# A change to a kernel

A Trainium2 kernel in raw Bass. Each change is traced through the code before it is run; then its result is given, and at the end why.

## The inputs

From the reference program:

~~~python
D_MODEL = 1024
BATCH = 1
SEQ = 512
DEPTH = 1
CHUNK = 64
N_META = 16
N_HEADS = 8
HEAD_DIM = 64
V_HEAD_DIM = 2 * HEAD_DIM
ATT_QK = N_HEADS * 2 * HEAD_DIM
ATT_V = N_HEADS * V_HEAD_DIM
CONV_CH = D_MODEL
CONV_K = 31
D_FF = 2816
FFN_CONV_K = 3
QB = 128
NEG_INF = -1e30
IN_COLS = 2 * ATT_QK + ATT_V + 2 * CONV_CH + 2 * D_MODEL
DEPTH_2 = 2
EXPAND = 2
D_MIX = EXPAND * D_MODEL
D_CONV = D_MIX // 2
D_RET = D_MIX - D_CONV
CONV_GROUPS = 8
CONV_K_2 = 3
RET_HEADS = 8
RET_HEAD_DIM = D_RET // RET_HEADS
CHUNK_2 = 128
ROPE_BASE = 10000.0
NORM_EPS = 1e-6
IN_COLS_2 = 4 * D_CONV + 4 * D_RET
_drawn_inputs = setup_inputs
def setup_inputs(seed=0):
    out = dict(first_inputs(seed))
    for name, value in second_inputs(seed + 1).items():
        if name != "x":
            out[name + "_2"] = value
    return out
def setup_inputs(seed=0):
    import zlib
    import numpy as np
    out = dict(_drawn_inputs(seed))
    spreads = {}
    factors = {'conv_ln_b': 3.718}
    for name, (base, spread) in spreads.items():
        noise = np.random.default_rng([zlib.crc32(name.encode()), seed]).standard_normal(out[name].shape)
        drawn = base * np.exp(spread * noise) if base else spread * noise
        out[name] = __import__('jax').numpy.asarray(drawn.astype(out[name].dtype))
    for name, factor in factors.items():
        out[name] = (out[name] * factor).astype(out[name].dtype)
    return out
~~~

## The kernel

This version passes the check below. Parts that the changes do not touch are left out, as marked.

~~~python
import concourse.bass as bass
from concourse import mybir
from contextlib import ExitStack
P = 128
D = 1024
KT = D // P
SEQ = 512
META = 16
T1 = META + SEQ
ROW = 576
LOW = 256
HIGH = T1 - LOW
CW = 256
NQT = SEQ // P
HD = 64
CHUNK = 64
TAPS = 31
PAD = TAPS - 1
# ... lines 19 to 32 left out
B_GLU, B_ATT, B_CO, B_WO, B_FF, B_LAY = 0, 4, 14, 16, 18, 35
# ... lines 34 to 40 left out
C_V = 512
V_CB, V_LW, V_LB, V_MIX, V_FFN, V_PRE, V_ADD = [C_V + 8 * n for n in range(6)] + [C_V + 56]
# ... lines 43 to 52 left out
G_TAPS = 10
A_TAPS = TAPS - G_TAPS
def build(nc, io, out):
    fp32, f32r, i32 = mybir.dt.float32, mybir.dt.float32r, mybir.dt.int32
    ALU, ACT, AX = mybir.AluOpType, mybir.ActivationFunctionType, mybir.AxisListType
    ds = bass.ds
# ... lines 59 to 66 left out
    with ctx:
        def sb(name, shape, dt=fp32, at=None):
            return (at or ctx).enter_context(nc.sbuf_tensor(name, shape, dt))
        def sem(name):
            return ctx.enter_context(nc.semaphore(name))
# ... lines 72 to 75 left out
        par = sb("par", [P, 640])
# ... lines 77 to 79 left out
        sq = sb("sq", [P, 2, T1])
        nf = sb("nf", [P, 2, T1])
# ... lines 82 to 101 left out
        with area:
            n_hi = sb("n_hi", [P, KT, ROW], f32r, area)
            n_lo = sb("n_lo", [P, KT, ROW], f32r, area)
# ... lines 105 to 108 left out
            with ExitStack() as a:
                m_hi = sb("m_hi", [P, KT, ROW], f32r, a)
                m_lo = sb("m_lo", [P, KT, ROW], f32r, a)
                with ExitStack() as c:
# ... lines 113 to 117 left out
                with ExitStack() as c:
                    z = sb("z", [P, 4, FPAD + T1], fp32, c)
# ... lines 120 to 133 stand in the diff
            with ExitStack() as r:
                h2 = sb("h2", [P, KT, SEQ], fp32, r)
# ... lines 136 to 141 left out
            with ExitStack() as r:
# ... lines 143 to 151 left out
        with ExitStack() as c:
            ob = sb("ob", [P, KT, SEQ], fp32, c)
# ... lines 154 to 160 left out
        acc = [ctx.enter_context(nc.psum_tensor(f"acc{j}", [P, 2, 512], fp32)) for j in range(2)]
        sc = ctx.enter_context(nc.psum_tensor("sc", [P, 2, 512], fp32))
        tr = ctx.enter_context(nc.psum_tensor("tr", [P, 2, 512], fp32))
# ... lines 164 to 174 left out
        evac = [sem(f"evac{j}") for j in range(2)]
# ... lines 176 to 190 left out
        def _(sp):
            def load(j, b, src, first=False, kt=KT):
# ... lines 193 to 195 left out
                sp.dma_start(raw[j][:, 0:kt, :], src).then_inc(raw_full[j], 16)
# ... lines 197 to 252 left out
        def _(pool):
# ... lines 254 to 259 left out
            pool.memset(u[:, :, 0:PAD], 0.0).then_inc(s["pads_done"], 1)
# ... lines 261 to 282 left out
            pool.wait_ge(s["n_full"], KT)
            pool.memset(atm, 0.0).then_inc(s["vm_zero"], 1)
            with pool.Fori(0, 4) as i:
                power(i + ST_HEADS, 10)
                pool.wait_ge(s["conv"], i * (2 * A_TAPS) + (8 * G_TAPS + 2 * A_TAPS))
                for n in range(2):
                    pool.wait_ge(s["mean_all"], i * 2 + n + 1)
                    pool.tensor_tensor(ssum[:, :], ssum[:, :], y[:, ds(i * 2 + n, 1), :].rearrange("p o n -> p (o n)"),
                                       ALU.add).then_inc(s["mean_all"], 1)
            power(ST_LN, 5)
            power(ST_FFN, 5)
            pool.memset(z[:, :, 0:FPAD], 0.0).then_inc(s["pads_done"], 1)
            for half in range(2):
                for jj in range(2):
                    pool.wait_ge(evac[jj], 2 * B_LAY - 1 + 2 * half)
                pool.memset(h[:, half * 4:half * 4 + 4, META:], 0.0).then_inc(s["h_zero"], 1)
            with pool.Fori(0, LAYERS) as l:
                power(l * LAY_ST + ST_LAY, 4)
                power(l * LAY_ST + ST_LAY + 1, 4)
                pool.wait_ge(s["st_pow"], l * LAY_ST + ST_LAY + 2)
                for hh in range(2):
# ... lines 304 to 313 left out
        def _(pe):
            def tile(j, jj, f, b, x_hi_, x_lo_, width, kt=KT, k0=0, start=True, stop=True,
                     ready=None, part=None, bank=0, e=None):
                ks = range(kt) if part is None else part
                if ks[0] == 0:
                    if jj == 0:
                        pe.wait_ge(lo_full[j], b + 1)
                    if start and (not bank or e is not None):
                        pe.wait_ge(evac[jj], (f if e is None else e) + 1)
                pieces = [(bank, 0, width, 0)] if width <= 512 else [(0, 0, LOW, 512 - LOW), (1, LOW, HIGH, 0)]
                for k in ks:
                    if ready is not None:
                        pe.wait_ge(s[ready[0]], ready[1] + k + 1)
                    passes = ((w_hi, x_lo_), (w_hi, x_hi_), (w_lo, x_hi_))
                    for p, (w, x) in enumerate(passes):
                        for bank, c, n, at_ in pieces:
                            last = pe.matmul(acc[jj][:, bank, at_:at_ + n], w[j][:, k, jj * P:(jj + 1) * P],
                                             x[:, k0 + k, c:c + n],
                                             start=start and k == 0 and p == 0,
                                             stop=stop and k == kt - 1 and p == 2)
                return last
# ... lines 335 to 338 left out
            def chunk(j, b, f, x_hi_, x_lo_, width, kt=KT, ready=None, steps=None, e=None):
                for jj, ks in steps(kt) if steps else ((0, range(kt)), (1, range(kt))):
                    last = tile(j, jj, f, b, x_hi_, x_lo_, width, kt, ready=None if jj else ready, part=ks, e=e)
                    if ks[-1] == kt - 1:
                        last.then_inc(acc_full[jj], 1)
# ... lines 344 to 363 left out
            def late_sums(n, m):
# ... lines 365 to 367 left out
                pe.wait_ge(s["sq_full"], m)
# ... lines 369 to 406 left out
            with pe.Fori(0, 4) as i:
# ... lines 408 to 432 left out
                def scores(uu):
# ... lines 434 to 442 left out
                    if kind is None:
                        for m in range(2):
                            part = slice(m * HD, (m + 1) * HD)
                            pe.matmul(sc[:, m, CHUNK:CHUNK + META], qT[part, hh, META + 3 * P:T1],
                                      kT[part, hh, 512:T1], start=True, stop=True)
                    for m in range(2):
                        part = slice(m * HD, (m + 1) * HD)
# ... lines 450 to 471 left out
                def weigh(uu):
# ... lines 473 to 475 left out
                    if uu == 0:
                        pe.wait_ge(evac[0], f1 + 2)
                        pe.wait_ge(evac[1], f1 + 2)
# ... lines 479 to 521 left out
            def g_conv(a, b):
                for x in range(a, b):
                    j, jj, k = x // (2 * KT), x // KT % 2, x % KT
                    last = tile(j, jj, 2 * B_CO - 2 + j, B_CO - 1, n_hi, n_lo, T1, part=[k])
                    if k == KT - 1:
                        last.then_inc(acc_full[jj], 1)
# ... lines 528 to 534 left out
            for q in range(NQT + 1):
                dst = tr[:, 0, q * P:(q + 1) * P] if q < NQT else tr[:, 1, 0:META]
# ... lines 537 to 539 left out
            g_conv(2, 17)
            pe.wait_ge(s["ss_full"], KT)
            token_sums(ST_LN, [ssum], T1 - P)
            g_conv(17, 24)
            pe.wait_ge(s["mean_full"], 1)
            broadcast(ST_LN, [tr], 1)
# ... lines 546 to 561 stand in the diff
                            pe.wait_ge(s["ss_full"], 2 * KT)
# ... lines 563 to 569 stand in the diff
                    up_pair(i)
# ... lines 571 to 583 stand in the diff
            pe.wait_ge(s["pos_f"], 1)
            pe.matmul(sc[:, 0, 0:SEQ], ones[0:1, 0:1].to_broadcast([1, P]), sin[0:1, :], start=True,
# ... lines 586 to 588 left out
            with pe.Fori(0, LAYERS) as l:
                b_l = l * LAY_B + B_LAY
                f_l = l * LAY_F + 2 * B_LAY
                e_l = l * LAY_E + 2 * B_LAY
# ... lines 593 to 597 left out
                for jj in range(2):
                    pe.wait_ge(evac[jj], e_l + 1)
                for k in range(KT):
                    pe.wait_ge(s["nh_full"], l * KT + (2 * KT + k + 1))
                    for w, x in ((w_hi, s_hi), (w_lo, s_hi), (w_hi, s_lo)):
                        if x is s_lo:
                            pe.wait_ge(s["n_full"], l * KT + (2 * KT + k + 1))
# ... lines 605 to 610 left out
                tile(1, 1, f_l + 1, b_l, s_hi, s_lo, SEQ, bank=1).then_inc(acc_full[1], 1)
                def head_pair(i, first):
# ... lines 613 to 615 left out
                    for q in range(NQT):
                        jj = q // 2
                        if q % 2 == 0:
                            pe.wait_ge(evac[jj], e1 + 2)
# ... lines 620 to 691 left out
                with pe.Fori(0, 4) as i:
                    b1, f1, e1 = b_l + i + 16, f_l + i + 32, e_l + i + 24
                    for jj, ks in steps_last_late(KT):
                        last = tile(0, jj, f1, b1, x_hi, x_lo, SEQ, stop=False,
                                    ready=("c_done", l * 8) if jj == 0 else None, part=ks, e=e1)
                    last.then_inc(s["wo_half"], 1)
                    for jj in range(2):
                        tile(1, jj, f1, b1, x_hi, x_lo, SEQ, k0=8, start=False,
                             ready=("ret_done", l * 8) if jj == 0 else None).then_inc(acc_full[jj], 1)
# ... lines 701 to 711 left out
        def one(ap):
            return ap.rearrange("p o n -> p (o n)")
# ... lines 714 to 716 left out
        def _(act):
            def hi(j, b, wait):
# ... lines 719 to 721 left out
                act.activation(w_hi[j][:, :, :], raw[j][:, :, :], ACT.Copy).then_inc(hi_full[j], 1)
            def hi_for(j, b, f):
                hi(j, b, (acc_full[1], f - 1))
            def copy_tile(jj, f, dst, func=ACT.Copy, scale=1.0, src=None):
                act.wait_ge(acc_full[jj], f + 1)
                act.activation(dst, pair(acc[jj]) if src is None else src, func, scale=scale).then_inc(evac[jj], 1)
            def square(n, t, src, wait, j=None, width=T1, first=False):
# ... lines 729 to 731 left out
                act.activation(sq[:, t % 2 if j is None else j, 0:width], src, ACT.Square).then_inc(s["sq_full"], 1)
# ... lines 733 to 739 left out
            def round_n(idx, width):
                for t in range(KT):
                    act.wait_ge(s["nf_full"], idx + (t + 1))
                    act.activation(n_hi[:, t, 0:width], nf[:, t % 2, 0:width], ACT.Copy).then_inc(s["nh_full"], 1)
            for n, name in enumerate(("lambda_q1", "lambda_k1", "lambda_q2", "lambda_k2")):
                act.dma_start(lam4[:, n * HD:(n + 1) * HD], io[name]).then_inc(s["ld_small"], 16)
            for q in range(NQT + 1):
# ... lines 747 to 750 left out
                act.activation((sq, nf)[q % 2].rearrange("p a n -> p (a n)")[:, 0:KT * n].rearrange("p (t n) -> p t n", n=n),
                               h[:, :, c:c + n], ACT.Square).then_inc(s["xsq_full"], 1)
# ... lines 753 to 755 left out
            act.activation(rb[:, 0, 0:META], tr[:, 1, 0:META], ACT.Copy).then_inc(s["rb_full"], 1)
# ... lines 757 to 760 left out
            act.activation(w_hi[1][:, :, :], raw[1][:, :, :], ACT.Copy).then_inc(hi_full[1], 1)
# ... lines 762 to 774 left out
            def heads(i, last):
                b1 = i * 2 + B_ATT + 1
                f1 = i * 4 + 2 * B_ATT + 2
                unit0 = i * UNITS
# ... lines 779 to 785 stand in the diff
                    act.wait_ge(s["s_max"], unit0 + uu + 1)
# ... lines 787 to 799 stand in the diff
                    act.wait_ge(s["at_psum"], unit0 + uu + 1)
                    if kind is not None:
                        n = (kind + 1) * P
                        act.activation(at[:, 0:n], tr[:, 0, 0:n], ACT.Copy)
                    act.activation(atm[0:META, 0:m], meta_turned(uu)[:, 0:m], ACT.Copy).then_inc(s["at_full"], 1)
# ... lines 805 to 815 left out
                copy_tile(0, f1, v[:, :, :].rearrange("p (a q) n -> p a (q n)", a=2), src=acc[0][:, :, :])
                copy_tile(1, f1, vm[0:META, :], src=acc[1][0:META, 0, 0:CW])
                copy_at(0)
                copy_o(0)
                hi_for(0, b1 + 1, f1 + 2)
                def copy_next(jj):
                    if last:
                        copy_tile(jj, f1 + 2, ga[:, jj, :], ACT.Tanh, scale=0.5)
                    else:
# ... lines 825 to 834 stand in the diff
                    copy_o(uu - 1)
                    if uu == UNITS - 2:
                        copy_next(0)
                    if uu in (3, 5):
                        jj = (uu - 3) // 2
                        copy_tile(jj, f1 + 1, one(ga[:, ds(i * 2 + jj, 1), :]), ACT.Tanh, scale=0.5)
                    if uu == 6:
                        hi_for(1, b1 + 1, f1 + 3)
                copy_at(UNITS - 1)
# ... lines 844 to 848 left out
            def g_conv(j, f, t):
                for jj in range(2):
                    act.wait_ge(s["ya_full"], t + jj + 3)
                    copy_tile(jj, f, ga[:, t + jj, :], ACT.Tanh, scale=0.5)
            g_conv(1, 2 * B_CO - 3, 2)
            hi_for(1, B_CO - 1, 2 * B_CO - 1)
            act.wait_ge(s["mean_bc"], 1)
            act.activation(rb[:, 1, 0:SEQ], tr[:, 0, :], ACT.Copy)
            act.activation(rb[:, 1, SEQ:T1], tr[:, 1, 0:META], ACT.Copy).then_inc(s["mean_full"], 1)
            for t in range(KT):
                square(0, t, y[:, t, :], (s["xc_full"], t + 1), first=t < 2)
# ... lines 860 to 874 stand in the diff
                    hi_for(1 - j, i + B_CO + j, f + 1)
# ... lines 876 to 882 stand in the diff
                    hi_for(1 - j, b, f + 1)
# ... lines 884 to 890 stand in the diff
            act.dma_start(cos[0:1, :].bitcast(i32), io["positions_2"]).then_inc(s["ld_pos"], 16)
            def up(b0, f0, g0, n, first=False):
                def up_pair(i, stats=False):
                    f, tl = i * 2 + f0, i * 2 + g0
                    for j in range(2):
                        if stats and j == 0:
                            rstd(BC_FFN, [tr], 1)
                        hi_for(j, i + b0 + 1, f + j + 2)
                        for jj in range(2):
                            c = tl + (jj + j * FT)
                            act.wait_ge(evac[jj], f + j + 2)
                            act.activation(zy[:, 2 * j + jj, :], z[:, 2 * j + jj, FPAD:], ACT.Identity,
                                           scale=par[:, ds(c + (C_FW + 2 * 44), 1)],
                                           bias=par[:, ds(c + C_FB, 1)]).then_inc(s["zy0_full"], 1)
                        if j == 0:
                            for jj in range(2):
                                act.wait_ge(s["ff"], tl * 4 + 3 + jj)
# ... lines 908 to 914 stand in the diff
                with act.Fori(1 if first else 0, n) as i:
# ... lines 916 to 923 left out
            def hi_half(jj, b, f):
                act.wait_ge(raw_full[1], b * 16 + 16)
                act.wait_ge(acc_full[jj], f)
                act.activation(w_hi[1][:, :, jj * P:(jj + 1) * P], raw[1][:, :, jj * P:(jj + 1) * P],
                               ACT.Copy).then_inc(s["half_hi"] if jj == 0 else hi_full[1], 1)
            for i in range(2):
                for j in range(2):
                    b, f = B_LAY - 2 + i, 2 * (B_LAY - 2 + i) + j
# ... lines 932 to 937 left out
                    for jj in range(2):
                        t = i * 4 + 2 * j + jj
                        act.wait_ge(evac[jj], f + 2)
                        act.wait_ge(s["ss_full"], t + (2 * KT - 1))
                        act.activation(sq[:, jj, 0:SEQ], ob[:, t, :], ACT.Square).then_inc(s["sq_full"], 1)
                        if t >= KT - 2:
                            hi_half(jj, B_LAY, f + 1)
            for l in range(LAYERS):
                b_l = l * LAY_B + B_LAY
                f_l = l * LAY_F + 2 * B_LAY
                e_l = l * LAY_E + 2 * B_LAY
                for t in range(KT):
                    act.wait_ge(s["h_full"], l * KT + (t + 1))
                    act.activation(s_hi[:, t, :], h[:, t, META:], ACT.Copy,
                                   scale=par[:, ds(l * 8 + (V_PRE + t), 1)]).then_inc(s["nh_full"], 1)
                    act.activation(h2[:, t, :], h[:, t, META:], ACT.Square).then_inc(s["hsq"], 1)
                def head_pair(i, first):
# ... lines 955 to 968 left out
                    if first:
                        act.wait_ge(s["st_bc"], l * LAY_BC + BC_LAY + 2)
                        act.activation(rp[:, :], tr[:, 1, :], ACT.Copy).then_inc(s["rb_full"], 1)
# ... lines 972 to 974 left out
                    for jj in range(2):
                        act.wait_ge(evac[jj], e_l + i * 3 + 4)
                        act.activation(rk[:, jj, :], rk[:, jj, :], ACT.Silu).then_inc(s["z_silu"], 1)
                    hi_for(1, b1 + 2, f1 + 5)
                    for hh in range(2):
                        act.wait_ge(s["ret_full"], hd0 + hh + 1)
                        act.activation(one(x_hi[:, ds(i * 2 + 8 + hh, 1), :]), nf[:, hh, 0:SEQ],
                                       ACT.Copy).then_inc(s["reth_full"], 1)
# ... lines 983 to 985 left out
                with act.Fori(0, 4) as i:
# ... lines 987 to 989 left out
                    for jj in range(2):
                        act.wait_ge(evac_b[jj], l * 8 + i + 5)
                        act.activation(cy[:, jj, :], cp[:, jj, FPAD:], ACT.Copy,
                                       scale=par[:, ds(l * 24 + i * 2 + (C_C2 + 16 + jj), 1)]).then_inc(s["cy0_full"], 1)
                    hi_for(1, b1 + 1, f1 + 3)
                    hi_for(0, b1 + 2, f1 + 4)
                    for jj in range(2):
                        act.wait_ge(evac[jj], e_l + i * 3 + 16)
                        act.activation(cz[:, jj, :], cz[:, jj, :], ACT.Silu).then_inc(s["cz_silu"], 1)
                    hi_for(1, b1 + 2, f1 + 5)
                    for jj in range(2):
                        act.wait_ge(s["cm_full"], tc + jj + 1)
                        act.activation(one(x_hi[:, ds(i * 2 + jj, 1), :]), nf[:, jj, 0:SEQ],
                                       ACT.Copy).then_inc(s["ch_full"], 1)
                def project(i, nxt=True):
# ... lines 1005 to 1007 left out
                    for jj in range(2):
                        act.wait_ge(acc_full[jj], f1 + 1)
                        act.wait_ge(s["ss_full"], l * (KT - 1) + i * 2 + (3 * KT + jj - 2))
                        act.activation(sq[:, jj, 0:SEQ], acc[jj][:, 0, :], ACT.Square).then_inc(s["sq_full"], 1)
                        act.activation(one(ob[:, ds(i * 2 + jj, 1), :]), acc[jj][:, 0, :], ACT.Copy).then_inc(evac[jj], 1)
# ... lines 1013 to 1027 left out
        def _(dve):
# ... lines 1029 to 1061 left out
            def column(c):
                return par[:, ds(c, 1)] if not isinstance(c, int) else par[:, c:c + 1]
# ... lines 1064 to 1096 left out
                    dve.tensor_scalar(dst, src, w, par[:, ds(t + V_CB, 1)], ALU.mult, ALU.add).then_inc(s["conv"], 1)
# ... lines 1098 to 1134 left out
            for jj in range(2):
                dve.wait_ge(evac[jj], 2 * B_ATT + 1)
# ... lines 1137 to 1142 left out
            with dve.Fori(0, 4) as i:
# ... lines 1144 to 1148 left out
                taps = [0]
                def conv(n):
                    for m in range(taps[0], taps[0] + n):
                        tap(i * 2 + m % 2, A_TAPS - 1 - m // 2,
                            None if m < 2 else i * (2 * A_TAPS) + (8 * G_TAPS + m - 1))
                    taps[0] += n
# ... lines 1155 to 1160 left out
                for uu in range(UNITS):
# ... lines 1162 to 1182 left out
                    dve.wait_ge(s["e_full"], unit0 + uu + 1)
# ... lines 1184 to 1191 left out
                    dve.scalar_tensor_tensor(out=e[0:m, r, 0, 0:end], in0=e[0:m, r, 1, 0:end], scalar=er[0:m, r, 0:1],
                                             in1=e[0:m, r, 0, 0:end], op0=ALU.mult, op1=ALU.add).then_inc(s["a_full"], 1)
# ... lines 1194 to 1198 left out
                        lo(1, b1 + 1)
                for hh in range(2):
# ... lines 1201 to 1214 stand in the diff
                                  pw[0:META, 8:10].rearrange("p (h o) -> p h o", o=1).to_broadcast([META, 2, P]),
                                  ALU.mult).then_inc(s["o_scaled"], 1)
                for hh in range(2):
                    rows_h = o_rows[:, hh, 0:SEQ].rearrange("p (q n) -> p q n", n=P)
                    dve.tensor_tensor(rows_h, rows_h,
# ... lines 1220 to 1226 stand in the diff
                for hh in range(2):
                    o_t, g_t = one(oT[:, ds(i * 2 + hh, 1), :]), one(ga[:, ds(i * 2 + hh, 1), :])
                    dve.tensor_tensor(o_t[:, 0:META], tr[:, 0, hh * META:(hh + 1) * META], g_t[:, 0:META], ALU.mult)
                    dve.tensor_tensor(o_t[:, META:], sc[:, hh, :], g_t[:, META:], ALU.mult).then_inc(s["ya_full"], 1)
            lo(1, B_CO - 1)
# ... lines 1232 to 1236 left out
            for t in range(KT):
                dve.tensor_tensor(y[:, t, :], y[:, t, :], rb[:, 1, :], ALU.subtract).then_inc(s["xc_full"], 1)
                if t:
                    add_square(0, t - 1, (s["sq_full"], t), (t - 1) % 2)
            add_square(0, KT - 1, (s["sq_full"], KT), 1)
            mean_square(BC_LN, 5, 1.0 / D, 1e-5)
            lo(0, B_CO)
# ... lines 1244 to 1250 stand in the diff
                    dve.wait_ge(s["su_full"], t - 1)
                dve.tensor_tensor(nf[:, t % 2, :], y[:, t, :], rb[:, 0, :], ALU.mult).then_inc(s["t_full"], 1)
# ... lines 1253 to 1257 left out
            with dve.Fori(0, 2) as i:
                for j in range(2):
                    f = i * 2 + 2 * B_CO + j
                    lo(1 - j, i + B_CO + j)
                    for jj in range(2):
                        t = i * 4 + 2 * j + jj
                        dve.wait_ge(acc_full[jj], f + 1)
                        dve.scalar_tensor_tensor(out=nf[:, jj, :], in0=one(ga[:, ds(t, 1), :]), scalar=1.0,
                                                 in1=pair(acc[jj]), op0=ALU.add, op1=ALU.mult).then_inc(evac[jj], 1)
                        dve.wait_ge(evac[jj], f + 2)
                        dve.scalar_tensor_tensor(out=nf[:, jj, :], in0=nf[:, jj, :], scalar=0.5,
# ... lines 1269 to 1276 stand in the diff
                    if i or j:
                        lo(1 - j, b + j)
                    for jj in range(2):
                        h_t = one(h[:, ds(i * 4 + 2 * j + jj, 1), META:])
                        dve.wait_ge(acc_full[jj], f + j + 1)
                        dve.tensor_tensor(h_t, acc[jj][:, j, :], h_t, ALU.add).then_inc(evac[jj], 1)
            with dve.Fori(0, 2) as i:
                for j in range(2):
                    b, f = i + B_WO + j, i * 2 + 2 * B_WO + j
                    lo(1 - j, b)
                    for jj in range(2):
                        h_t = one(h[:, ds(i * 4 + 2 * j + jj, 1), :])
                        dve.wait_ge(acc_full[jj], f + 1)
                        dve.tensor_tensor(h_t, pair(acc[jj]), h_t, ALU.add).then_inc(evac[jj], 1)
# ... lines 1291 to 1298 stand in the diff
            start_sum(3)
            ss_now[0] = 3
            dve.wait_ge(s["pads_done"], 2)
            def up(b0, f0, g0, n):
                lo(1, b0)
                dve.wait_ge(s["rb_full"], BC_FFN + 1)
                with dve.Fori(0, n) as i:
                    f, tl = i * 2 + f0, i * 2 + g0
                    for j in range(2):
                        for jj in range(2):
                            z_t = z[:, 2 * j + jj, FPAD:]
                            dve.wait_ge(acc_full[jj], f + j + 1)
                            dve.tensor_tensor(z_t, pair(acc[jj]), rb[:, 0, :], ALU.mult).then_inc(evac[jj], 1)
                        lo(j, i + b0 + 1)
                        for k in (1, 0):
                            for jj in range(2):
# ... lines 1315 to 1319 left out
                                dve.scalar_tensor_tensor(out=zy[:, c, :], in0=z[:, c, k:k + T1],
                                                         scalar=par[:, ds(tl + (C_FW + k * 44 + jj + j * FT), 1)],
                                                         in1=zy[:, c, :], op0=ALU.mult, op1=ALU.add).then_inc(s["ff"], 1)
                    for jj in range(2):
                        dve.wait_ge(s["ffs_full"], tl + jj + 1)
                        dve.wait_ge(s["ff"], tl * 4 + 7 + jj)
# ... lines 1326 to 1333 stand in the diff
                b_g = g * FF_B + B_FF
# ... lines 1335 to 1364 left out
            def lo_half(jj, l):
                dve.wait_ge(*((s["half_hi"], l + 1) if jj == 0 else (hi_full[1], l * LAY_B + B_LAY + 1)))
                c = slice(jj * P, (jj + 1) * P)
                dve.tensor_tensor(w_lo[1][:, :, c], raw[1][:, :, c], w_hi[1][:, :, c].bitcast(fp32),
                                  ALU.subtract).then_inc(s["half_lo"] if jj == 0 else lo_full[1], 1)
            for i in range(2):
                for j in range(2):
                    b, f = B_LAY - 2 + i, 2 * (B_LAY - 2 + i)
                    if i or j:
                        lo(1 - j, b + j)
                    for jj in range(2):
                        t = i * 4 + 2 * j + jj
                        dve.wait_ge(acc_full[jj], f + j + 1)
                        dve.tensor_tensor(ob[:, t, :], acc[jj][:, j, :], h[:, t, META:], ALU.add).then_inc(evac[jj], 1)
                        if t == KT - 2:
                            add_square(2 * KT, t, (s["sq_full"], t + 2 * KT + 1), jj, width=SEQ)
                            lo_half(0, 0)
                    if t < KT - 1:
                        for jj in range(2):
                            t = i * 4 + 2 * j + jj
                            add_square(2 * KT, t, (s["sq_full"], t + 2 * KT + 1), jj, width=SEQ)
            dve.wait_ge(s["trig_done"], 2)
            for l in range(LAYERS):
                b_l = l * LAY_B + B_LAY
                f_l = l * LAY_F + 2 * B_LAY
                e_l = l * LAY_E + 2 * B_LAY
                st_l = l * LAY_ST + ST_LAY
                bc_l = l * LAY_BC + BC_LAY
                ss_l = l * (KT - 1) + 3 * KT - 1
                mean_square(bc_l, 4, 1.0 / D, 1e-6)
                lo_half(1, l)
                dve.wait_ge(s["h_zero"], 2)
                dve.wait_ge(s["st_bc"], bc_l + 1)
                for t in range(KT + 2):
                    if t < KT:
                        if t >= 2:
                            dve.wait_ge(s["h_full"], l * KT + (t - 1))
                        dve.scalar_tensor_tensor(out=nf[:, t % 2, 0:SEQ], in0=ob[:, t, :],
                                                 scalar=par[:, ds(l * 8 + (V_ADD + t), 1)], in1=tr[:, 0, :],
                                                 op0=ALU.mult, op1=ALU.mult).then_inc(s["post"], 1)
                        dve.wait_ge(s["post"], l * KT + t + 1)
                        dve.tensor_tensor(h[:, t, META:], h[:, t, META:], nf[:, t % 2, 0:SEQ],
                                          ALU.add).then_inc(s["h_full"], 1)
                    if 1 <= t <= KT:
                        dve.wait_ge(s["nh_full"], l * KT + (2 * KT + t))
                        dve.scalar_tensor_tensor(out=s_lo[:, t - 1, :], in0=h[:, t - 1, META:],
                                                 scalar=par[:, ds(l * 8 + (V_PRE + t - 1), 1)],
                                                 in1=s_hi[:, t - 1, :].bitcast(fp32), op0=ALU.mult,
                                                 op1=ALU.subtract).then_inc(s["n_full"], 1)
                def head_pair(i, first):
                    b1, f1 = b_l + i * 2, f_l + i * 4
                    hd0 = l * 8 + i * 2
                    def rotate(jj, f, dst, before, bank, read, n):
# ... lines 1418 to 1425 left out
                        dve.tensor_tensor(dst[:, jj, :], dst[:, jj, :], t2, ALU.add).then_inc(s["qk_full"], 1)
# ... lines 1427 to 1444 left out
                    if first:
                        dve.wait_ge(s["hsq"], l * KT + KT)
                        dve.tensor_reduce(ssum[:, 0:SEQ], h2[:, :, :].rearrange("p t n -> p n t"),
                                          AX.X, ALU.add).then_inc(s["hsum"], 1)
# ... lines 1449 to 1455 left out
                    def scale_z(jj):
                        dve.wait_ge(acc_full[jj], f1 + 4)
                        dve.tensor_tensor(rk[:, jj, :], acc[jj][:, 0, :], rp[:, :], ALU.mult).then_inc(evac[jj], 1)
# ... lines 1459 to 1468 left out
                    dve.tensor_scalar(var[:, 0:8], head_ms[:, 0:8], 1.0 / P, 1e-6, ALU.mult, ALU.add).then_inc(s["st_var"], 1)
# ... lines 1470 to 1569 left out
def constants():
    import numpy as np
    half = P // 2
# ... lines 1573 to 1593 left out
~~~

## The check

Each version is built for the chip and then run in the instruction-level simulator with its race detector on. The run must end, and the outputs must be finite and agree with the reference within bounds. A version can fail by a data race, a semaphore race, a deadlock, NaN or inf, wrong values, a read of memory that it has not written, or a refusal by the build. The simulator fills memory that was never written with NaN and refuses most reads of bytes that still belong to an earlier tile.

## Change 1, to the kernel above

~~~diff
--- before.py
+++ after.py
@@ -120,14 +120,16 @@
                     zy = sb("zy", [P, 4, T1], fp32, c)
                     outs = sb("outs", [P, 2, D], fp32, c)
             with ExitStack() as c:
-                sb("conv", [P, KT * (PAD + 2 * T1)], fp32, c)
+                sb("conv", [P, KT * (PAD + 2 * T1) + 16], fp32, c)
+                with ExitStack() as r:
+                    u_lo = sb("u_lo", [P, KT, ROW], f32r, r)
                 kT = sb("kT", [P, 2, T1], fp32, c)
                 qT = sb("qT", [P, 2, T1], fp32, c)
                 v = sb("v", [P, NQT, CW], fp32, c)
                 vm = sb("vm", [P, CW], fp32, c)
+                e = sb("e", [P, 2, 2, T1], fp32, c)
                 ga = sb("ga", [P, KT, T1], fp32, c)
                 oT = sb("oT", [P, KT, T1], fp32, c)
-                e = sb("e", [P, 2, 2, T1], fp32, c)
         with ExitStack() as c:
             s_hi = sb("s_hi", [P, KT, SEQ], f32r, c)
             s_lo = sb("s_lo", [P, KT, SEQ], f32r, c)
@@ -546,16 +548,16 @@
             g_conv(24, 32)
             with pe.Fori(0, 2) as i:
                 for j in range(2):
-                    chunk(j, i + B_CO, i * 2 + 2 * B_CO + j, n_hi, n_lo, T1,
+                    chunk(j, i + B_CO, i * 2 + 2 * B_CO + j, m_hi, u_lo, T1,
                           ready=("ul_full", 0) if j == 0 else None, steps=None if j else steps_in_turn)
             with pe.Fori(0, 2) as i:
                 for j in range(2):
-                    chunk(j, i + B_WO, i * 2 + 2 * B_WO + j, m_hi, m_lo, T1,
+                    chunk(j, i + B_WO, i * 2 + 2 * B_WO + j, n_hi, n_lo, T1,
                           ready=("m_done", 0) if j == 0 else None, steps=None if j else steps_last_late)
             def feed_forward(b0, f0, g0, n, kt, first=False):
                 def up_pair(i, stats=False):
                     for x, (jj, ks) in enumerate(steps_in_turn(KT)):
-                        last = tile(0, jj, i * 2 + f0, i + b0, n_hi, n_lo, T1, ready=None if jj else ("n_full", KT), part=ks)
+                        last = tile(0, jj, i * 2 + f0, i + b0, m_hi, m_lo, T1, ready=None if jj else ("n_full", KT), part=ks)
                         if ks[-1] == KT - 1:
                             last.then_inc(acc_full[jj], 1)
                         if stats and x == 3:
@@ -563,7 +565,7 @@
                             token_sums(ST_FFN, [ssum], T1 - P)
                         if stats and x == 9:
                             broadcast(ST_FFN, [tr], 1)
-                    chunk(1, i + b0, i * 2 + f0 + 1, n_hi, n_lo, T1)
+                    chunk(1, i + b0, i * 2 + f0 + 1, m_hi, m_lo, T1)
                 if first:
                     up_pair(0, True)
                 with pe.Fori(1 if first else 0, n) as i:
@@ -571,13 +573,13 @@
                 b, f = b0 + n, f0 + 2 * n
                 for j, ks in ((0, range(kt - 2)), (1, range(3)), (0, range(kt - 2, kt)), (1, range(3, kt))):
                     for jj in range(2):
-                        last = tile(j, jj, f + j, b, m_hi, m_lo, SEQ, kt, ready=("gl_full", g0) if jj == 0 else None,
+                        last = tile(j, jj, f + j, b, n_hi, n_lo, SEQ, kt, ready=("gl_full", g0) if jj == 0 else None,
                                     part=ks, bank=j, e=f + j if j == 0 else f)
                         if ks[-1] == kt - 1:
                             last.then_inc(acc_full[jj], 1)
                 for j in range(2):
                     for jj in range(2):
-                        tile(j, jj, f + 2 + j, b + 1, m_hi, m_lo, SEQ, kt, bank=j,
+                        tile(j, jj, f + 2 + j, b + 1, n_hi, n_lo, SEQ, kt, bank=j,
                              e=f + 1 + j).then_inc(acc_full[jj], 1)
             for g in range(2):
                 feed_forward(g * FF_B + B_FF, g * (2 * FF_B) + 2 * B_FF, g * KT, 4, KT, g == 0)
@@ -779,7 +781,7 @@
                 for jj in range(2):
                     copy_tile(jj, f1 - 1, kT[:, jj, :])
                 hi_for(1, b1, f1 + 1)
-                def exps(uu):
+                def exps(uu, maps=(0, 1)):
                     kind, r = KINDS[uu % 5], uu % 2
                     m = META if kind is None else P
                     keys = META if kind is None else min(META + (kind + 1) * P, 512)
@@ -787,13 +789,14 @@
                     if kind is None:
                         act.activation(x3[:, :, :], sc[:, :, CHUNK:CHUNK + META], ACT.Copy).then_inc(s["x3_full"], 1)
                     c = unit_col(uu)
-                    for x in range(2):
+                    for x in maps:
                         last = act.activation(e[0:m, r, x, 0:keys], sc[0:m, x, 0:keys], ACT.Exp,
                                               bias=mx[0:m, r, x:x + 1], accum_out=eu[0:m, c, x:x + 1])
                         if kind == 3:
                             last = act.activation(e[:, r, x, 512:T1], x3[:, x, :], ACT.Exp,
                                                   bias=mx[:, r, x:x + 1], accum_out=eu[:, c, 2 + x:3 + x])
-                    last.then_inc(s["e_full"], 1)
+                    if 1 in maps:
+                        last.then_inc(s["e_full"], 1)
                 def copy_at(uu):
                     kind = KINDS[uu % 5]
                     m = META if kind is None else P
@@ -825,10 +828,11 @@
                         copy_tile(jj, f1 + 2, qT[:, jj, :], scale=HD ** -0.5)
                 for uu in range(2, UNITS):
                     if uu % 5 == 4:
-                        exps(uu)
+                        exps(uu, (0,))
+                        copy_at(uu - 1)
+                        exps(uu, (1,))
                         if uu == UNITS - 1:
                             copy_next(1)
-                        copy_at(uu - 1)
                     else:
                         copy_at(uu - 1)
                         exps(uu)
@@ -860,15 +864,16 @@
             g_conv(0, 2 * B_CO - 2, 4)
             hi_for(0, B_CO, 2 * B_CO)
             rstd(BC_LN, [tr], 1)
-            g_conv(1, 2 * B_CO - 1, 6)
             for t in range(KT):
+                if t == 3:
+                    g_conv(1, 2 * B_CO - 1, 6)
                 act.wait_ge(s["t_full"], t + 1)
                 if t >= 2:
                     act.wait_ge(s["ul_full"], t - 1)
                 act.activation(sq[:, t % 2, :], nf[:, t % 2, :], ACT.Silu, scale=par[:, V_LW + t:V_LW + t + 1],
                                bias=par[:, V_LB + t:V_LB + t + 1]).then_inc(s["su_full"], 1)
                 act.wait_ge(s["su_full"], t + 1)
-                act.activation(n_hi[:, t, 0:T1], sq[:, t % 2, :], ACT.Copy).then_inc(s["uh_full"], 1)
+                act.activation(m_hi[:, t, 0:T1], sq[:, t % 2, :], ACT.Copy).then_inc(s["uh_full"], 1)
             with act.Fori(0, 2) as i:
                 for j in range(2):
                     f = i * 2 + 2 * B_CO + j
@@ -876,7 +881,7 @@
                     for jj in range(2):
                         t = i * 4 + 2 * j + jj
                         act.wait_ge(s["m_full"], t + 1)
-                        act.activation(one(m_hi[:, ds(t, 1), 0:T1]), nf[:, jj, :], ACT.Copy).then_inc(s["mh_full"], 1)
+                        act.activation(one(n_hi[:, ds(t, 1), 0:T1]), nf[:, jj, :], ACT.Copy).then_inc(s["mh_full"], 1)
             for i in range(2):
                 for j in range(2):
                     b, f = i + B_WO + j, i * 2 + 2 * B_WO + j
@@ -884,7 +889,7 @@
                     for jj in range(2):
                         t = i * 4 + 2 * j + jj
                         act.wait_ge(evac[jj], f + 2)
-                        act.activation(one(n_hi[:, ds(t, 1), 0:T1]), one(h[:, ds(t, 1), :]), ACT.Copy,
+                        act.activation(one(m_hi[:, ds(t, 1), 0:T1]), one(h[:, ds(t, 1), :]), ACT.Copy,
                                        scale=par[:, ds(V_FFN + t, 1)]).then_inc(s["nh_full"], 1)
                         act.wait_ge(s["ss_full"], t + (KT - 1))
                         act.activation(sq[:, jj, :], one(h[:, ds(t, 1), :]), ACT.Square).then_inc(s["sq_full"], 1)
@@ -908,7 +913,7 @@
                                 act.activation(zy[:, jj, :], zy[:, jj, :], ACT.Silu).then_inc(s["ffs_full"], 1)
                     for jj in range(2):
                         act.wait_ge(s["g_full"], tl + jj + 1)
-                        act.activation(one(m_hi[:, ds(i * 2 + jj, 1), 0:SEQ]), nf[:, jj, 0:SEQ], ACT.Copy).then_inc(s["gh_full"], 1)
+                        act.activation(one(n_hi[:, ds(i * 2 + jj, 1), 0:SEQ]), nf[:, jj, 0:SEQ], ACT.Copy).then_inc(s["gh_full"], 1)
                 hi_for(1, b0, f0 + 1)
                 if first:
                     up_pair(0, True)
@@ -1201,14 +1206,14 @@
                     g_t = one(ga[:, ds(i * 2 + hh, 1), :])
                     dve.wait_ge(evac[hh], f1 + 3)
                     dve.tensor_scalar(g_t, g_t, 1.0, sub_w[:, :], ALU.add, ALU.mult).then_inc(s["gs"], 1)
-                conv(6)
+                conv(7)
                 dve.wait_ge(s["o_full"], unit0 + UNITS)
                 dve.tensor_tensor(head_ms[:, :], eu[:, :, 0:1].rearrange("p u o -> p (u o)"),
                                   eu[:, :, 0:1].rearrange("p u o -> p (u o)"), ALU.mult).then_inc(s["s0sq"], 1)
                 dve.wait_ge(s["s0sq"], i + 1)
                 dve.scalar_tensor_tensor(out=var[:, :], in0=head_ms[:, :], scalar=1e-6, in1=ms[:, :], op0=ALU.mult,
                                          op1=ALU.add).then_inc(s["st_var"], 1)
-                conv(2)
+                conv(2 * A_TAPS - taps[0])
                 dve.wait_ge(s["st_pow"], i + ST_HEADS + 1)
                 dve.tensor_tensor(o_meta[:, 0:2 * P].rearrange("p (h n) -> p h n", n=P),
                                   o_meta[:, 0:2 * P].rearrange("p (h n) -> p h n", n=P),
@@ -1220,7 +1225,6 @@
                                       pw[:, 4 * hh:4 * hh + 4].rearrange("p (q o) -> p q o", o=1).to_broadcast([P, NQT, P]),
                                       ALU.mult).then_inc(s["o_scaled"], 1)
                 lo(0, b1 + 2)
-                conv(2 * A_TAPS - taps[0])
                 assert steps[0] == SM_STEPS and taps[0] == 2 * A_TAPS
                 dve.wait_ge(s["gs"], i * 2 + 2)
                 dve.wait_ge(s["o_turned"], i + 1)
@@ -1244,7 +1248,7 @@
             dve.wait_ge(s["rb_full"], BC_LN + 1)
             def rest_u(t):
                 dve.wait_ge(s["uh_full"], t + 1)
-                dve.tensor_tensor(n_lo[:, t, 0:T1], sq[:, t % 2, :], n_hi[:, t, 0:T1].bitcast(fp32),
+                dve.tensor_tensor(u_lo[:, t, 0:T1], sq[:, t % 2, :], m_hi[:, t, 0:T1].bitcast(fp32),
                                   ALU.subtract).then_inc(s["ul_full"], 1)
             for t in range(KT):
                 if t >= 2:
@@ -1269,8 +1273,8 @@
                                                  in1=one(oT[:, ds(t, 1), :]), op0=ALU.mult,
                                                  op1=ALU.add).then_inc(s["m_full"], 1)
                         dve.wait_ge(s["mh_full"], t + 1)
-                        dve.tensor_tensor(one(m_lo[:, ds(t, 1), 0:T1]), nf[:, jj, :],
-                                          one(m_hi[:, ds(t, 1), 0:T1]).bitcast(fp32), ALU.subtract).then_inc(s["m_done"], 1)
+                        dve.tensor_tensor(one(n_lo[:, ds(t, 1), 0:T1]), nf[:, jj, :],
+                                          one(n_hi[:, ds(t, 1), 0:T1]).bitcast(fp32), ALU.subtract).then_inc(s["m_done"], 1)
                     dve.wait_ge(s["m_done"], i * 4 + (2 * j + 2))
             def add_to_h(i, b, f):
                 for j in range(2):
@@ -1291,8 +1295,8 @@
                     for jj in range(2):
                         t = i * 4 + 2 * j + jj
                         dve.wait_ge(s["nh_full"], t + (KT + 1))
-                        dve.scalar_tensor_tensor(out=one(n_lo[:, ds(t, 1), 0:T1]), in0=one(h[:, ds(t, 1), :]),
-                                                 scalar=column(t + V_FFN), in1=one(n_hi[:, ds(t, 1), 0:T1]).bitcast(fp32),
+                        dve.scalar_tensor_tensor(out=one(m_lo[:, ds(t, 1), 0:T1]), in0=one(h[:, ds(t, 1), :]),
+                                                 scalar=column(t + V_FFN), in1=one(m_hi[:, ds(t, 1), 0:T1]).bitcast(fp32),
                                                  op0=ALU.mult, op1=ALU.subtract).then_inc(s["n_full"], 1)
                         add_square(KT, t, (s["sq_full"], t + (KT + 1)), jj)
             mean_square(BC_FFN, 5, 1.0 / D, 1e-6)
@@ -1326,8 +1330,8 @@
                         dve.tensor_tensor(nf[:, jj, 0:SEQ], zy[:, jj, META:], zy[:, 2 + jj, META:], ALU.mult).then_inc(s["g_full"], 1)
                     for jj in range(2):
                         dve.wait_ge(s["gh_full"], tl + jj + 1)
-                        dve.tensor_tensor(one(m_lo[:, ds(i * 2 + jj, 1), 0:SEQ]), nf[:, jj, 0:SEQ],
-                                          one(m_hi[:, ds(i * 2 + jj, 1), 0:SEQ]).bitcast(fp32),
+                        dve.tensor_tensor(one(n_lo[:, ds(i * 2 + jj, 1), 0:SEQ]), nf[:, jj, 0:SEQ],
+                                          one(n_hi[:, ds(i * 2 + jj, 1), 0:SEQ]).bitcast(fp32),
                                           ALU.subtract).then_inc(s["gl_full"], 1)
                     dve.wait_ge(s["gl_full"], tl + 2)
             for g in range(2):
~~~

### Trace

1. Hunks in order.
- Allocation: "conv" grows by 16 words, `u_lo` is a new nested tensor after it, `e` moves ahead of `ga`.
- PE: the B_CO chunks read `m_hi, u_lo`; the B_WO chunks read `n_hi, n_lo`; up tiles read `m_hi, m_lo`; down tiles read `n_hi, n_lo`.
- ACT: `exps` takes `maps`, with `copy_at` between the halves for uu%5==4; `g_conv(1, ..., 6)` moves to t==3; Silu results go to `m_hi`, the mix to `n_hi`, the FFN input to `m_hi`, the gated product to `n_hi`.
- DVE: conv counts become 7 and the remainder, the last conv call goes; `rest_u` writes `u_lo`, the mix rest `n_lo`, the FFN rest `m_lo`, the gated rest `n_lo`.

2. Layout, in bytes from the start of `area`'s printed tensors. `n_hi` is 8*576*4 = 18432, so 0..18432, and `n_lo` is 18432..36864. Relative to the next base, `m_hi` is 0..18432 and `m_lo` 18432..36864. "conv" is 8704*4 = 34816. `u_lo` is 34816..53248. `kT` ends at 39040, `qT` at 43264, `v` at 47360, `vm` at 48384, `e` at 56832. So `ga` and `oT` lie beyond `u_lo`, and the mix can still read them. The growth is 64 bytes; the total is not printed.

3. Does the early write of `m_hi` hit live conv data? The lines that place `u` and `y` are left out. Their sizes, 8*558*4 = 17856 and 8*528*4 = 16896, fill the old reserve exactly. With `u` first, `y` begins at 17856 and `m_hi[:, 7]` spans 16128..18240, touching only `y[:, 0]`. DVE reads that tile for `t_full` 1, and ACT's t=7 has waited for `t_full` 8. In that order nothing is hit; the order itself is not printed.

4. Does `u_lo` overwrite attention operands in use? It is written from `rest_u`, after BC_LN. The heads finish through `o_full` and `o_turned`, which DVE awaited before the gate products, so the E, K and V reads are behind. The PE reader waits `ul_full`, so every `u_lo` tile is written first.

5. `g_conv` at t==3: can ACT stall the LN loop for ever? Tiles t=0..2 need only DVE. At t==3 ACT waits for `acc_full` of `g_conv(24, 32)`, which PE issues after the LN broadcast and before any `ul_full` wait. DVE's `lo(1, B_CO - 1)` is earlier in its queue. No cycle appears. ACT's later writes to `n_hi` come after this wait, so these gate matmuls have finished reading `n_hi`.

6. `exps` halves: only the call with 1 in maps increments `e_full`, so once per unit. `copy_at(uu-1)` waits for `at_psum` of unit uu-1, which needs `e_full` of uu-1, already given. The repeated `s_max` wait is harmless. A kind of None at index 4 would increment `x3_full` twice; `KINDS` is left out, though `x3` must be filled before kind 3 uses it. The conv total stays `2 * A_TAPS` = 42, asserted right below, and Pool runs `power(i + ST_HEADS, 10)` before its conv wait.

7. Mix and B_WO: the mix goes to `n_hi` while B_CO reads `m_hi, u_lo`, so they are disjoint. The FFN input goes to `m_hi`/`m_lo` behind `evac[jj], f + 2` with f ≥ 2*B_WO, after B_CO has ended. B_WO reads `n_hi, n_lo`, not overwritten there.

8. Down projections now read `n_hi, n_lo`. What else occupies those bytes before the last read? `s_hi` and `ob` are each the first tensor of a `with ExitStack() as c:` opened after `area` closes. They therefore start at or below where `n_hi` starts, as far as the printed lines show. `ob` is 8*512*4 = 16384 bytes: with coinciding bases, 0..16384, inside `n_hi`. Anything entered in `area` earlier is in left-out lines; only 16384 bytes or more of it would take `ob` clear.

9. When is `ob` first written? At the last down projection: `dve.tensor_tensor(ob[:, t, :], acc[jj][:, j, :], h[:, t, META:], ALU.add)` for i=0, after `acc_full[jj]` reaches f+1. The 17 weight steps from B_FF=18 to B_LAY=35 fit 6+6+5, so the last group has kt=6 and `f` = 2*(B_LAY-2) = 66. Before the change these down tiles read `m_hi, m_lo`, whose bytes start 36864 higher, clear of `ob`.

10. Run it. PE finishes tiles (0, jj) at f=66; DVE writes `ob[:, 0]` (0..2048) and `ob[:, 1]` (2048..4096), incrementing evac to 68. PE's second set is `tile(j, jj, f + 2 + j, b + 1, n_hi, n_lo, SEQ, kt, bank=j, e=f + 1 + j)`. For j=0 it waits `evac[jj]` ≥ f+2 = 68, exactly those `ob` writes. It then reads `n_hi[:, 0, 0:512]` at 0..2048, which now holds `ob[:, 0]`. Output tiles 4 to 7 are thus built from overwritten operands on every schedule.

11. Is any of it unordered as well? DVE goes on: `lo(0, b + 1)`, then it waits `acc_full` = f+2 and writes `ob[:, 2]` and `ob[:, 3]`, 4096..8192. PE's tile (0, 0) of the second set needs only `lo_full[0]` and `evac[0]` ≥ 68, both given before those writes. It reads `n_hi[:, 1]` at 2304..4352, `n_hi[:, 2]` at 4608..6656 and `n_hi[:, 3]` at 6912..8960. No semaphore orders these reads with the two `ob` writes: `acc_full` f+2 covers the first set only. The Trainium skill's architecture overview states that engines run in parallel and synchronize only through semaphores, so this pair is a race.

12. Remaining places. Up tiles of a later group read `m_hi`/`m_lo` and only the gate writes touch `n_hi`. `z` starts at 36864 past the second base, beyond `m_lo`, and its pad memset follows the FFN statistics, after the last `u_lo` read. Nothing further is found there.

13. Weighing: the overlap of `ob` with `n_hi` gives both wrong operands and an unordered DVE write against PE reads. With the race detector on, the unordered pair should be reported before the outputs are compared. Wrong values is the second candidate. The open point is what the left-out lines put at the base of `area`. The forecast is a data race at the last down projection.

Verdict before the run: it fails with a data race (chance of passing: 22 in 100).

### Result

The version read memory that it had not written, or went out of bounds.

~~~text
RuntimeError: Attempt to read data for sbuf tensor n_hi (id: 38) accessed memory that's potentially conflicting with
  - ob (line 69, 
~~~

## Trying a fix

Steps 8 to 11 found this fault: the message, cut after `ob (line 69, `, names the same pair, `n_hi` read under `ob`. A repair needs the last group's down operands clear of each `ob` write. The upper 24576 bytes of the `n_hi`/`n_lo` pair hold its twelve tiles.

~~~diff
--- before.py
+++ after.py
@@ -101,4 +101,8 @@
         area = ExitStack()
         with area:
+            with ExitStack() as r:
+                sb("dn_at", [P, 6 * SEQ], fp32, r)
+                dn_hi = sb("dn_hi", [P, 6, SEQ], f32r, r)
+                dn_lo = sb("dn_lo", [P, 6, SEQ], f32r, r)
             n_hi = sb("n_hi", [P, KT, ROW], f32r, area)
             n_lo = sb("n_lo", [P, KT, ROW], f32r, area)
@@ -572,7 +576,8 @@
                     up_pair(i)
                 b, f = b0 + n, f0 + 2 * n
+                d_hi, d_lo = (n_hi, n_lo) if kt == KT else (dn_hi, dn_lo)
                 for j, ks in ((0, range(kt - 2)), (1, range(3)), (0, range(kt - 2, kt)), (1, range(3, kt))):
                     for jj in range(2):
-                        last = tile(j, jj, f + j, b, n_hi, n_lo, SEQ, kt, ready=("gl_full", g0) if jj == 0 else None,
+                        last = tile(j, jj, f + j, b, d_hi, d_lo, SEQ, kt, ready=("gl_full", g0) if jj == 0 else None,
                                     part=ks, bank=j, e=f + j if j == 0 else f)
                         if ks[-1] == kt - 1:
@@ -580,5 +585,5 @@
                 for j in range(2):
                     for jj in range(2):
-                        tile(j, jj, f + 2 + j, b + 1, n_hi, n_lo, SEQ, kt, bank=j,
+                        tile(j, jj, f + 2 + j, b + 1, d_hi, d_lo, SEQ, kt, bank=j,
                              e=f + 1 + j).then_inc(acc_full[jj], 1)
             for g in range(2):
@@ -896,4 +901,5 @@
             act.dma_start(cos[0:1, :].bitcast(i32), io["positions_2"]).then_inc(s["ld_pos"], 16)
             def up(b0, f0, g0, n, first=False):
+                d_hi = n_hi if 2 * n == KT else dn_hi
                 def up_pair(i, stats=False):
                     f, tl = i * 2 + f0, i * 2 + g0
@@ -914,5 +920,5 @@
                     for jj in range(2):
                         act.wait_ge(s["g_full"], tl + jj + 1)
-                        act.activation(one(n_hi[:, ds(i * 2 + jj, 1), 0:SEQ]), nf[:, jj, 0:SEQ], ACT.Copy).then_inc(s["gh_full"], 1)
+                        act.activation(one(d_hi[:, ds(i * 2 + jj, 1), 0:SEQ]), nf[:, jj, 0:SEQ], ACT.Copy).then_inc(s["gh_full"], 1)
                 hi_for(1, b0, f0 + 1)
                 if first:
@@ -1305,4 +1311,5 @@
             dve.wait_ge(s["pads_done"], 2)
             def up(b0, f0, g0, n):
+                d_hi, d_lo = (n_hi, n_lo) if 2 * n == KT else (dn_hi, dn_lo)
                 lo(1, b0)
                 dve.wait_ge(s["rb_full"], BC_FFN + 1)
@@ -1331,6 +1338,6 @@
                     for jj in range(2):
                         dve.wait_ge(s["gh_full"], tl + jj + 1)
-                        dve.tensor_tensor(one(n_lo[:, ds(i * 2 + jj, 1), 0:SEQ]), nf[:, jj, 0:SEQ],
-                                          one(n_hi[:, ds(i * 2 + jj, 1), 0:SEQ]).bitcast(fp32),
+                        dve.tensor_tensor(one(d_lo[:, ds(i * 2 + jj, 1), 0:SEQ]), nf[:, jj, 0:SEQ],
+                                          one(d_hi[:, ds(i * 2 + jj, 1), 0:SEQ]).bitcast(fp32),
                                           ALU.subtract).then_inc(s["gl_full"], 1)
                     dve.wait_ge(s["gl_full"], tl + 2)
@@ -1380,4 +1387,6 @@
                         t = i * 4 + 2 * j + jj
                         dve.wait_ge(acc_full[jj], f + j + 1)
+                        if t == KT - 2:
+                            dve.wait_ge(acc_full[1], f + j + 1)
                         dve.tensor_tensor(ob[:, t, :], acc[jj][:, j, :], h[:, t, META:], ALU.add).then_inc(evac[jj], 1)
                         if t == KT - 2:
~~~

`dn_hi` starts 12288 bytes above `n_hi`'s base, past `ob` tiles 0 to 5. Tiles 6 and 7 may overlap it, and the added wait holds both until the last matmul has read. The new tensors end at 36864 and need no more space. The risks are the left-out calls for the last group, taken as kt=6 and n=3, and tensors entered after `ob`. A pass is more likely than not. Chance of passing: 77 in 100.

The patched version passed the check.

The run confirms that the fault is gone; the patched version was not run on a chip. The patch cures it and keeps the change. "clear of each `ob` write" is too strong: `ob` tiles 6 and 7 may share bytes with `dn_hi`, and the added wait orders them. That wait gives up the overlap of the `t == KT - 2` add with PE's last tile; no run tested it alone. The kt=6 and n=3 calls rest on left-out lines.

## Why change 1 failed

The deciding rule is the stated check's refusal of a read of bytes that belong to another tile; here that tile is `ob`, which is opened later but written before the read. In the kernel before change 1 the down tiles read `m_hi, m_lo`, placed after `n_hi` and `n_lo`. A chip would be harmed: by the code's own order, the second set multiplies bytes already overwritten with `ob`.

The trace in hindsight. Step 13 went wrong: "the unordered pair should be reported before the outputs are compared". It weighed a race only against wrong values and assumed that the overwritten read itself would go unnoticed. Step 10 had followed that read to `n_hi[:, 0]` "on every schedule", but ended it as wrong operands. The stated check refuses such a read, and with coinciding bases this read comes before the unordered reads of step 11 in PE's queue.

Steps 8 to 10 hold otherwise. Step 11's second fault also stands on the printed waits, but was not run to a report. The patched version lacks it, since `ob[:, 2]` and `ob[:, 3]` end below the first byte of `dn_hi`.

To carry over. When operands move to other buffers, check which later-scoped tensors reuse the new buffers' bytes and whether one is written before the last read. If a semaphore already puts such a write before a read, expect the simulator to refuse that read before it reports a race whose read comes later in the same queue.
